# A change to a kernel

A Trainium2 kernel in raw Bass. Each change is traced through the code before it is run; then its result is given, and at the end why.

## The inputs

From the reference program:

~~~python
D_MODEL = 1024
BATCH = 1
SEQ = 256
DEPTH = 2
CHUNK = 64
N_BRANCH = 3
POOL_GROUPS = 4
POOL_GW = 128
POOL_W = POOL_GROUPS * POOL_GW
POOL_WINDOWS = (2, 4, 8, 16)
ML_HEADS = 4
ML_DH = 128
ML_W = ML_HEADS * ML_DH
CONV_W = 4
FOX_HEADS = 8
FOX_DH = 64
FOX_W = FOX_HEADS * FOX_DH
Q_BLOCK = 128
D_FF = 2816
N_EXPERTS = 8
TOP_K = 2
D_FF_EXPERT = 3584
MOE_BLOCK = 128
NORM_EPS = 1e-6
IN_SIZES = (POOL_W, ML_W, ML_W, ML_W, ML_W, ML_HEADS, ML_HEADS, FOX_W, FOX_W, FOX_W, FOX_HEADS, N_BRANCH * D_MODEL)
IN_W = sum(IN_SIZES)
N_DENSE = (DEPTH + 1) // 2
N_MOE = DEPTH // 2
DEPTH_2 = 1
HEAD_DIM = 64
RWKV_HEADS = 6
RWKV_W = RWKV_HEADS * HEAD_DIM
D_DECAY_LORA = 64
D_AAA_LORA = 64
D_GATE_LORA = 128
RWKV_SPLITS = (RWKV_W, RWKV_W, RWKV_W, D_DECAY_LORA, D_AAA_LORA, D_GATE_LORA)
RWKV_COLS = sum(RWKV_SPLITS)
GN_EPS = 64e-5
NSA_Q_HEADS = 6
NSA_KV_GROUPS = 2
NSA_Q_PER_KV = NSA_Q_HEADS // NSA_KV_GROUPS
NSA_W = NSA_Q_HEADS * HEAD_DIM
NSA_N_BRANCH = 3
CMP_LEN = 32
def setup_inputs(seed=0):
    out = dict(first_inputs(seed))
    for name, value in second_inputs(seed + 1).items():
        if name != "x":
            out[name + "_2"] = value
    return out
def setup_inputs(seed=0):
    import zlib
    import numpy as np
    out = dict(_drawn_inputs(seed))
    spreads = {}
    factors = {'ml_b_i': 64.0,
     'post_mix_norm_2': 3.577,
     'pre_ffn_norm_2': 3.566,
     'post_ffn_norm_2': 18.462,
     'rw_k_k_2': 27.071,
     'rw_k_a_2': 4.239,
     'rw_gn_w_2': 4.492,
     'rw_gn_b_2': 5.612,
     'cmp_pe_k_2': 64.0,
     'cmp_pe_v_2': 8.0,
     's5_lam_re_2': 64.0,
     's5_lam_im_2': 26.096,
     's5_log_dt_2': 27.136,
     's5_b_re_2': 37.088,
     's5_b_im_2': 36.808,
     's5_c_re_2': 35.6,
     's5_c_im_2': 36.2,
     'conv_b_2': 3.63,
     'ple_norm_2': 35.787}
    for name, (base, spread) in spreads.items():
        noise = np.random.default_rng([zlib.crc32(name.encode()), seed]).standard_normal(out[name].shape)
        drawn = base * np.exp(spread * noise) if base else spread * noise
        out[name] = __import__('jax').numpy.asarray(drawn.astype(out[name].dtype))
    for name, factor in factors.items():
        out[name] = (out[name] * factor).astype(out[name].dtype)
    return out
~~~

## The kernel

This version passes the check below. Parts that the changes do not touch are left out, as marked.

~~~python
from contextlib import ExitStack
import numpy as np
import concourse.bass as bass
from concourse import mybir
F32 = mybir.dt.float32
I32 = mybir.dt.int32
ALU = mybir.AluOpType
ACT = mybir.ActivationFunctionType
AX = mybir.AxisListType
P = 128
T = 256
TT = T // P
# ... lines 13 to 52 left out
class Machine:
# ... lines 54 to 67 left out
        self.rotation, self.rotated = list(range(self.slots)), 0
        self.loads, self.newest = [0] * SLOTS, [None] * SLOTS
        self.number = {}
        self.issued = 0
        self.used = 0
        self.owed = 0
        self.ahead = 10 ** 6
        self.ring = self.sb("ring", [P, SLOTS, SLAB])
        self.bank = [ctx.enter_context(nc.psum_tensor(f"bank{i}", [P, 512], F32)) for i in range(8)]
    def sb(self, name, shape, dt=F32, ctx=None):
        self.made = self.names.get(name, 0)
        self.names[name] = self.made + 1
        name = f"{name}_{self.made}" if self.made else name
        return (ctx or self.ctx).enter_context(self.nc.sbuf_tensor(name, shape, dt))
    def signals(self, n):
        got = self.pools[self.turn][self.taken:self.taken + n]
        self.taken += n
        assert len(got) == n, "more semaphores than a pool has"
        return [Signal(s) for s in got]
    def sem(self):
        return self.signals(1)[0].sem
    def clear_last(self, sp):
        for s in self.pools[1 - self.turn][:self.dirty[1 - self.turn]]:
            sp.sem_clear(s)
    def end_block(self):
        self.dirty[self.turn] = self.taken
        self.turn, self.taken = 1 - self.turn, 0
    def use_slots(self, slots):
        self.rotation, self.rotated = slots, 0
    def place(self, entry, slot):
        self.slot_of.append(slot)
        self.last_use.append(self.newest[slot])
        self.newest[slot] = len(self.plan)
        if entry:
            self.loads[slot] += 1
        self.load_no.append(self.loads[slot])
        self.plan.append(entry)
    def add_slab(self, key, src, kt, n):
        self.number[key] = len(self.plan)
        self.place((src, kt, n), self.rotation[self.rotated % len(self.rotation)])
        self.rotated += 1
    def hold(self, slot):
        self.place(None, slot)
    def slab_view(self, i):
        _, kt, n = self.plan[i]
        return self.ring[:, self.slot_of[i], 0:kt * n].rearrange("p (k n) -> p k n", k=kt)
    def issue(self, sp, upto):
        for i in range(self.issued, min(upto, len(self.plan))):
            if self.last_use[i] is not None and self.last_use[i] >= self.used:
                break
            if self.plan[i]:
                if self.last_use[i] is not None:
                    sp.wait_ge(self.slabs_used, self.last_use[i] + 1)
                sp.dma_start(self.slab_view(i), self.plan[i][0]).then_inc(self.slab_in[self.slot_of[i]], 16)
            self.issued = i + 1
    def prefetch(self, sp):
        self.issue(sp, self.ahead)
        self.clear_last(sp)
    def slab(self, pe, key):
        i = self.number[key]
        pe.wait_ge(self.slab_in[self.slot_of[i]], 16 * self.load_no[i])
        return self.slab_view(i)
    def done_with_slab(self):
        self.owed += 1
    def mm(self, pe, out, lhsT, rhs, start, stop, signal=None, **kw):
        ins = pe.matmul(out, lhsT, rhs, start=start, stop=stop, **kw)
        if signal is not None:
            signal.on(ins)
        elif self.owed:
            ins.then_inc(self.slabs_used, self.owed)
            self.used += self.owed
            self.owed = 0
        return ins
    def settle(self, pe, signal):
        pe.wait_ge(signal.sem, signal.n)
        if self.owed:
            pe.sem_inc(self.slabs_used, self.owed)
            self.used += self.owed
            self.owed = 0
def rows(w, c0, n):
# ... lines 148 to 164 stand in the diff
        w = a["w_in"][l]
        m.use_slots([2, 3, 0, 1] if l else [0, 1, 2, 3])
        for key, c in (("pool", C_POOL), ("mlq", C_MLQ), ("mlk", C_MLK), ("mlv", C_MLV), ("mlo", C_MLO),
                       ("fxq", C_FXQ), ("fxk", C_FXK), ("fxv", C_FXV)):
            m.add_slab((l, key), rows(w, c, 512), KD, 512)
        for kind, n, last in mlstm_units() + fox_units():
            if kind == "seven" and last == MIX_ORDER[-1] and MIX_SEVEN[n][0] == "gate":
                _, b, h = MIX_SEVEN[n]
                m.add_slab((l, "gate", b, h), rows(w, C_GATE + b * D + h * 512, 512), KD, 512)
            if kind == "br" and last == 3:
                b, h = n // 2, n % 2
                m.add_slab((l, "br", b, h), rows(a[("w_br_pool", "w_br_ml")[b]][l], h * 512, 512), 4, 512)
        for slot in (4, 5):
            m.hold(slot)
        for h in range(2):
            m.add_slab((l, "br", 2, h), rows(a["w_br_fox"][l], h * 512, 512), 4, 512)
        for h in range(2):
            m.add_slab((l, "out", h), rows(a["w_out"][l], h * 512, 512), KD, 512)
        m.use_slots([4, 5, 0, 1, 2, 3] if l else [4, 5, 2, 3, 0, 1])
        if l == 0:
            for s in range(0, D_FF, 512):
                n = min(512, D_FF - s)
                m.add_slab(("ffg", s), rows(a["ff_w_gate"][0], s, n), KD, n)
                m.add_slab(("ffu", s), rows(a["ff_w_up"][0], s, n), KD, n)
            for s in (512 * i for i in DOWN_ORDER):
                n = min(512, D_FF - s)
                m.add_slab(("ffd", s), a["ff_w_down"][0][s:s + n, :].rearrange("(k p) n -> p k n", p=P), n // P, D)
def plan_second(m):
    a = m.a
    w = a["w_in_2"][0]
    m.use_slots([0, 1, 2, 3, 2, 0, 1, 3, 0, 1])
    for key, c, n in (("kv", C2_KC, 512), ("k", 384, 384), ("lora", C2_WL, 256), ("q", C2_Q, 384), ("kw", C2_KW, 274),
                      ("r", 0, 384), ("v", 768, 384), ("s5", C2_S5, 256)):
        m.add_slab(("2", key), rows(w, c, n), KD, n)
    for slot in (2, 3, 4, 5):
        m.hold(slot)
    for h in range(2):
        m.add_slab(("2", "out", h), rows(a["w_out_2"][0], h * 512, 512), KD, 512)
    m.use_slots([2, 3, 4, 5, 0])
    for s in range(0, D_FF, 512):
        n = min(512, D_FF - s)
        m.add_slab(("2g", s), rows(a["w_up_2"][0], s, n), KD, n)
        m.add_slab(("2u", s), rows(a["w_up_2"][0], D_FF + s, n), KD, n)
    for s in (512 * i for i in DOWN_ORDER):
        n = min(512, D_FF - s)
        m.add_slab(("2d", s), a["w_down_2"][0][s:s + n, :].rearrange("(k p) n -> p k n", p=P), n // P, D)
    m.add_slab(("2", "ple"), a["w_ple_2"][0].rearrange("(k p) n -> p k n", p=P), 2, D)
    for h in range(2):
        m.add_slab(("2", "pgate", h), rows(a["w_ple_gate_2"][0], h * 512, 512), KD, 512)
PARAM_ROWS = [
    [("mix_norm_g", 0, 8), ("pool_scale", 0, 4), ("ml_conv_w", 0, 32), ("ml_norm_g", 0, 4), ("ffn_norm_g", 0, 8),
     ("mix_norm_g", 1, 8), ("pool_scale", 1, 4), ("ml_conv_w", 1, 32), ("ml_norm_g", 1, 4), ("ffn_norm_g", 1, 8),
     ("final_norm_g", None, 8)],
    [("pre_mix_norm_2", 0, 8), ("post_mix_norm_2", 0, 8), ("pre_ffn_norm_2", 0, 8), ("post_ffn_norm_2", 0, 8),
     ("ple_norm_2", 0, 8), ("shift_mu_2", 0, 11), ("rw_w0_2", 0, 3), ("rw_a0_2", 0, 3), ("rw_k_k_2", 0, 3),
     ("rw_k_a_2", 0, 3), ("rw_r_k_2", 0, 3), ("rw_gn_w_2", 0, 3), ("rw_gn_b_2", 0, 3),
     ("s5_lam_re_2", 0, 8), ("s5_lam_im_2", 0, 8), ("s5_d_2", 0, 2), ("conv_b_2", 0, 22), ("cmp_pe_k_2", 0, 16)],
    [("conv_w_2", 0, 128)],
    [("conv_w_2", 128, 4), ("conv_b_2", 22, 22), ("cmp_pe_v_2", 0, 16)],
]
def flat(ap):
    if len(ap.shape) == 1:
        return ap
    if len(ap.shape) == 2:
        return ap.rearrange("a b -> (a b)")
    return ap.rearrange("a b c -> (a b c)")
def param_source(a, name, at, n):
    if name in ("conv_w_2", "conv_b_2"):
        v = flat(a[name])
        return v[at * P:(at + n) * P].rearrange("(r p) -> r p", p=P)
    v = flat(a[name]) if at is None else flat(a[name][at])
    return v.rearrange("(r p) -> r p", p=P)
def setup(m):
    nc, a = m.nc, m.a
    m.xT = m.sb("xT", [P, KD, T])
    m.hT = m.sb("hT", [P, KD, T])
    m.ident = m.sb("ident", [P, P])
    m.ones = m.sb("ones", [P, P])
    m.pair_ones = m.sb("pair_ones", [P, P])
    m.dist = m.sb("dist", [P, 384])
# ... lines 245 to 576 left out
class Filler:
# ... lines 578 to 584 left out
    def start(self, units):
        self.units, self.made, self.moved = units, 0, 0
        self.first = min(n for kind, n, _ in units if kind == "seven")
        self.ready, self.out, self.t, self.added = self.m.signals(4)
    def count_at(self, n, p):
        return self.units.index(("seven", n, p)) + 1
# ... lines 591 to 610 left out
    def make(self, pe, count):
        for _ in range(count):
# ... lines 613 to 616 left out
            if kind == "br":
                self.branch(pe, ps, n, p)
# ... lines 619 to 621 left out
    def branch(self, pe, ps, i, c):
        m, b, h = self.m, i // 2, i % 2
        w = m.slab(pe, (self.l, "br", b, h))
        for k in range(4):
            m.mm(pe, ps, w[:, k, c * P:(c + 1) * P], self.ys[b][:, k, :], k == 0, k == 3, self.ready if k == 3 else None)
        if c == 3:
            m.done_with_slab()
# ... lines 629 to 645 left out
    def move(self, act, count):
        for _ in range(count):
# ... lines 648 to 653 left out
            elif p in (2, 5, 3):
# ... lines 655 to 666 left out
    def sum_weights(self, v, k, n):
        if n > self.first:
            v.wait_ge(self.ready.sem, self.count_at(n - 1, 4))
        self.m.slab(v, self.key(n))
        k.step(self.weights(n).make4(v), self.t)
        if n + 1 < len(MIX_SEVEN):
            self.sum_early(v, k, n + 1, self.t)
    def add_00(self, v, k, n):
        v.wait_ge(self.out.sem, self.count_at(n, 2))
        to = self.quarter(n, 0, 0)
        k.step(v.tensor_tensor(to, to, self.shaped(n, self.copy[2]), ALU.add), self.added)
    def add_rest(self, v, k, n):
        v.wait_ge(self.out.sem, self.count_at(n, 3))
        for p, t in ((3, 0), (5, 1)):
            to = self.quarter(n, 1, t)
            k.step(v.tensor_tensor(to, to, self.shaped(n, self.copy[p]), ALU.add), self.added)
# ... lines 683 to 696 left out
        fill = Filler(m, l, fk, fv, logits, (y_pool, y_ml), br)
# ... lines 698 to 848 left out
                for n, j in ((4, 0), (8, 1)):
                    ins = v.tensor_scalar(ex[0:n, j, :], ex[0:n, j, :], 1.0, None, ALU.add)
                plus_ready.on(ins)
                taps(2, 4)
                v.wait_ge(one_in.sem, 1)
                v.wait_ge(ln_ready.sem, 2)
                for f, n, j in ((gf[:], 4, 0), (ff[0:8, :], 8, 1)):
                    k.step(v.scalar_tensor_tensor(out=f, in0=f, scalar=0.0, in1=ab[0:n, j, :], op0=ALU.min,
                                                  op1=ALU.subtract))
                    k.step(v.tensor_copy(ex[0:n, j, :], f))
                    k.step(v.tensor_tensor_scan(f, one[0:n, :], ex[0:n, j, :], 0.0, ALU.mult, ALU.add))
                k.step(v.tensor_tensor(gi[:], gi[:], gf[:], ALU.subtract))
                k.step(v.tensor_scalar(ff[0:8, :], ff[0:8, :], -1.0, None, ALU.mult))
                v.wait_ge(pool_ready.sem, 1)
                for g in range(4):
                    v.tensor_scalar(y_pool[:, g, :], half(5 + g // 2, g % 2), par(m, "pool_scale", l, g), None, ALU.mult)
                v.wait_ge(pair_ready.sem, 4)
                v.tensor_scalar(of_head(1)[:, 2:4, :], m.bank[0][64:128].rearrange("p (c n) -> p c n", c=2), FOX_DH ** -0.5, None,
                                ALU.mult)
            @block.sync
            def _(sp):
                m.prefetch(sp)
        m.end_block()
def mlstm(m, l, ctx, qk, mv, mo, gi, gf, y_ml, fill):
    nc = m.nc
    sb = lambda name, shape: m.sb(f"{name}_{l}", shape, ctx=ctx)
    M = sb("run_max", [P, T])
    FM = sb("f_plus_m", [P, T])
    GT = sb("G_col", [P, TT, 4])
    E = sb("ml_E", [P, 2, 384])
    W = sb("ml_W", [P, 2, 384])
    Pm = sb("ml_P", [P, 2, 384])
    floor, h = (m.ring[:, SLOTS - 1, i * 512:(i + 1) * 512].rearrange("p (b n) -> p b n", b=2) for i in range(2))
    sq, den, rs = E[:, :, 0:T], W[:, :, 0:T], Pm[:, :, 0:T]
    vchain, achain, stats, gt_ready, gt_out, bc_ready, e_ready, w_ready, qk_ready, p_ready, nd_ready, h_ready, sq_ready, \
        ms_ready, rs_ready, floor_ready, den_ready, head_out, rows_zero, gchain = m.signals(20)
    fill.start(mlstm_units())
    first, second, a, b_, c, d = 0, 1, 2, 3, 4, 5
    shares = lambda i, place: MLSTM_SHARES[place if place < 2 else 4 * i + place]
    with nc.Block() as block:
        @block.vector
        def _(v):
            k = Engine(v, vchain.sem)
            def exponents(i):
                b = i % 2
                v.wait_ge(bc_ready.sem, i + 1)
                neg = m.bank[0 + b][:, 0:T]
                v.scalar_tensor_tensor(out=E[:, b, 0:T], in0=neg, scalar=-1.0, in1=m.kmask[:, 0:T], op0=ALU.mult, op1=ALU.add)
                k.step(v.scalar_tensor_tensor(out=E[:, b, T:384], in0=neg[:, P:T], scalar=-1.0, in1=m.kmask[:, T:384],
                                              op0=ALU.mult, op1=ALU.add), e_ready)
            def weigh(i):
                b = i % 2
                v.wait_ge(w_ready.sem, i + 1)
                v.wait_ge(qk_ready.sem, i + 1)
                k.step(v.scalar_tensor_tensor(out=Pm[:, b, :], in0=m.bank[2 + b][:, 0:384], scalar=ML_DH ** -0.5,
                                              in1=W[:, b, :], op0=ALU.mult, op1=ALU.mult), p_ready)
            def divide(i):
                b = i % 2
                v.wait_ge(den_ready.sem, i + 1)
                k.step(v.tensor_tensor(den[:, b, :], den[:, b, :], floor[:, b, :], ALU.max))
                k.step(v.reciprocal(den[:, b, :], den[:, b, :]))
                k.step(v.tensor_tensor(h[:, b, :], m.bank[4 + b][:, 0:T], den[:, b, :], ALU.mult), h_ready)
            def norm(i):
                b = i % 2
                v.wait_ge(rs_ready.sem, i + 1)
                k.step(v.reciprocal(rs[:, b, :], rs[:, b, :]))
                k.step(v.scalar_tensor_tensor(out=h[:, b, :], in0=h[:, b, :], scalar=par(m, "ml_norm_g", l, i),
                                              in1=rs[:, b, :], op0=ALU.mult, op1=ALU.mult))
                k.step(v.tensor_tensor(y_ml[:, i, :], h[:, b, :], mo[:, i, :], ALU.mult), head_out)
            v.wait_ge(rows_zero.sem, 2)
            k.step(v.tensor_tensor_scan(M[0:4, :], gi[:], gi[:], 0.0, ALU.max, ALU.max))
            k.step(v.tensor_tensor(FM[0:4, :], gf[:], M[0:4, :], ALU.add), stats)
            v.wait_ge(gt_ready.sem, 1)
            k.step(v.tensor_copy(GT[:], m.bank[0][:, 0:8].rearrange("p (t h) -> p t h", t=TT)), gt_out)
            exponents(0)
            exponents(1)
            weigh(0)
            weigh(1)
            fill.sum_weights(v, k, 0)
            for i in range(ML_HEADS):
# ... lines 929 to 954 stand in the diff
            for x in (M, FM):
                k.step(g.memset(x[:], 0.0), rows_zero)
        @block.scalar
        def _(act):
            def weights(i):
                b = i % 2
                act.wait_ge(e_ready.sem, i + 1)
                act.activation(floor[:, b, :], m.bank[0 + b][:, T:2 * T], ACT.Exp, scale=-1.0).then_inc(floor_ready.sem, 1)
                act.activation(W[:, b, 0:T], E[:, b, 0:T], ACT.Exp, bias=GT[:, 0, i:i + 1])
                act.activation(W[:, b, T:384], E[:, b, T:384], ACT.Exp, bias=GT[:, 1, i:i + 1]).then_inc(w_ready.sem, 1)
            fill.move(act, shares(0, first))
            act.wait_ge(gt_out.sem, 1)
            weights(0)
            weights(1)
            fill.move(act, shares(0, second))
            for i in range(ML_HEADS):
                b = i % 2
                act.wait_ge(nd_ready.sem, i + 1)
                act.activation(den[:, b, :], m.bank[4 + b][:, T:2 * T], ACT.Abs).then_inc(den_ready.sem, 1)
                fill.move(act, shares(i, a))
                act.wait_ge(h_ready.sem, i + 1)
                act.activation(sq[:, b, :], h[:, b, :], ACT.Square).then_inc(sq_ready.sem, 1)
                fill.move(act, shares(i, b_))
                act.wait_ge(ms_ready.sem, i + 1)
                act.activation(rs[:, b, :], m.bank[b][:, 0:T], ACT.Sqrt, scale=1.0 / ML_DH,
                               bias=m.eps[:, 0:1]).then_inc(rs_ready.sem, 1)
                fill.move(act, shares(i, c))
                if i + 1 < ML_HEADS:
                    fill.move(act, shares(i, d))
                if i + 2 < ML_HEADS:
                    act.wait_ge(head_out.sem, i + 1)
                    weights(i + 2)
        @block.tensor
        def _(pe):
            fill.make(pe, shares(0, first))
            pe.wait_ge(stats.sem, 1)
            for t in range(TT):
                ins = pe.transpose(m.bank[0][:, 4 * t:4 * t + 4], gi[:, t * P:(t + 1) * P], m.ident[0:4, 0:4])
            ins.then_inc(gt_ready.sem, 1)
            pe.wait_ge(gt_out.sem, 1)
            def scores(i):
                b = i % 2
                if i >= 2:
                    pe.wait_ge(head_out.sem, i - 1)
                pe.matmul(m.bank[0 + b][:, 0:T], m.onehot[:, i, :], M[:], start=True, stop=True)
                pe.matmul(m.bank[0 + b][:, T:2 * T], m.onehot[:, i, :], FM[:], start=True, stop=True).then_inc(bc_ready.sem, 1)
                pe.matmul(m.bank[2 + b][:, 0:T], qk[:, 4 + i, 0:P], qk[:, i, :], start=True, stop=True)
                pe.matmul(m.bank[2 + b][:, T:384], qk[:, 4 + i, P:T], qk[:, i, P:T], start=True, stop=True).then_inc(qk_ready.sem, 1)
            scores(0)
            scores(1)
            fill.make(pe, shares(0, second))
            for i in range(ML_HEADS):
                b = i % 2
                pe.wait_ge(p_ready.sem, i + 1)
                for o, w0, w1 in ((0, mv[:, 0, i * P:(i + 1) * P], mv[:, 1, i * P:(i + 1) * P]), (T, m.ones[:], m.ones[:])):
                    pe.matmul(m.bank[4 + b][:, o:o + T], w0, Pm[:, b, 0:T], start=True, stop=True)
                    ins = pe.matmul(m.bank[4 + b][:, o + P:o + T], w1, Pm[:, b, T:384], start=False, stop=True,
                                    skip_group_check=True)
                ins.then_inc(nd_ready.sem, 1)
                fill.make(pe, shares(i, a))
                fill.make(pe, shares(i, b_))
                pe.wait_ge(sq_ready.sem, i + 1)
                pe.matmul(m.bank[b][:, 0:T], m.ones[:], sq[:, b, :], start=True, stop=True).then_inc(ms_ready.sem, 1)
                fill.make(pe, shares(i, c))
                if i + 1 < ML_HEADS:
                    fill.make(pe, shares(i, d))
                if i + 2 < ML_HEADS:
                    scores(i + 2)
        @block.sync
        def _(sp):
            m.prefetch(sp)
    m.end_block()
def attention(m, name, ctx, heads, put, fill=None, early=None):
    nc = m.nc
    n = len(heads)
    S = m.sb(f"S_{name}", [P, 2, 384], ctx=ctx)
    X, PT = (m.ring[:, SLOTS - 1, c:c + 768].rearrange("p (a n) -> p a n", a=2) for c in (0, 3072))
    mx = m.sb(f"mx_{name}", [P, 2, 2], ctx=ctx)
    sm = m.sb(f"sm_{name}", [P, 2, 2], ctx=ctx)
    sc_ready, vchain, s_ready, max_ready, x_ready, p_ready, pt_ready, pt_out, o_ready, o_out = m.signals(10)
    if fill:
        fill.start(fox_units())
    if early:
        early.start()
    share = [FOX_FIRST[i] + FOX_SECOND[i] for i in range(FOX_HEADS)]
    with nc.Block() as block:
        @block.tensor
        def _(pe):
            def scores(i):
                q, k = heads[i]["q"], heads[i]["k"]
                b = i % 2
                if i >= 2:
                    pe.wait_ge(s_ready.sem, i - 1)
                row = heads[i].get("row")
                for t, (c, s) in enumerate(((0, P), (P, T))):
                    ins = pe.matmul(m.bank[b][:, c:c + s], q[:, t * P:(t + 1) * P], k[:, 0:s], start=True, stop=row is None)
                    if row is not None:
                        ins = pe.matmul(m.bank[b][:, c:c + s], row[0], row[1][:, 0:s], start=False, stop=True)
                ins.then_inc(sc_ready.sem, 1)
            if fill:
                fill.make(pe, FOX_LEAD)
            scores(0)
            for i in range(n):
                b = i % 2
                for j in range(FOX_FIRST[i] + 1 if fill else 1):
                    if j == (1 if fill and i == 0 else 0) and i + 1 < n:
                        scores(i + 1)
                    if j < (FOX_FIRST[i] if fill else 0):
                        fill.make(pe, 1)
                pe.wait_ge(p_ready.sem, i + 1)
                if i >= 2:
                    pe.wait_ge(pt_out.sem, i - 1)
                pe.transpose(m.bank[2 + b][:, 0:P], X[:, b, 0:P], m.ident[:])
                pe.transpose(m.bank[2 + b][:, P:T], X[:, b, P:T], m.ident[:])
                pe.transpose(m.bank[2 + b][:, T:384], X[:, b, T:384], m.ident[:]).then_inc(pt_ready.sem, 1)
                if fill:
                    fill.make(pe, FOX_SECOND[i])
                pe.wait_ge(pt_out.sem, i + 1)
                o = m.bank[4 + (i // 2) % 2]
                c = T * (i % 2)
                if i >= 4 and i % 2 == 0:
                    pe.wait_ge(o_out.sem, i - 2)
                pe.matmul(o[:, c:c + T], heads[i]["v"][:, 0, :], PT[:, b, 0:T], start=i % 2 == 0, stop=True, skip_group_check=True)
                pe.matmul(o[:, c + P:c + T], heads[i]["v"][:, 1, :], PT[:, b, T:384], start=False, stop=True,
                          skip_group_check=True).then_inc(o_ready.sem, 1)
            if early:
                stay_awake(m, pe, 0, 4)
        @block.vector
        def _(v):
            k = Engine(v, vchain.sem)
            def soften(i):
                b = i % 2
                v.wait_ge(sc_ready.sem, i + 1)
                if i >= 2:
                    v.wait_ge(x_ready.sem, 2 * (i - 1))
                k.step(v.scalar_tensor_tensor(out=S[:, b, :], in0=heads[i]["mask"][:], scalar=-heads[i]["slope"],
                                              in1=m.bank[b][:, 0:384], op0=ALU.mult, op1=ALU.add), s_ready)
                v.tensor_reduce(mx[:, b, 0:1], S[:, b, 0:P], AX.X, ALU.max, negate=True)
                k.step(v.tensor_reduce(mx[:, b, 1:2], S[:, b, P:384], AX.X, ALU.max, negate=True), max_ready)
            soften(0)
            for i in range(n):
                b = i % 2
                if i + 1 < n:
                    soften(i + 1)
                v.wait_ge(x_ready.sem, 2 * (i + 1))
                k.step(v.reciprocal(sm[:, b, :], sm[:, b, :]))
                v.tensor_scalar(X[:, b, 0:P], X[:, b, 0:P], sm[:, b, 0:1], None, ALU.mult)
                k.step(v.tensor_scalar(X[:, b, P:384], X[:, b, P:384], sm[:, b, 1:2], None, ALU.mult), p_ready)
                v.wait_ge(pt_ready.sem, i + 1)
                if i >= 2:
# ... lines 1105 to 1118 stand in the diff
                    v.wait_ge(o_ready.sem, i + 1)
                    for h in range(2):
                        r = slice(64 * h, 64 * h + 64)
                        o_out.on(put(v, i // 2, r, m.bank[4 + (i // 2) % 2][r, h * T:(h + 1) * T]))
                    v.wait_ge(o_out.sem, i + 1)
        if early:
            @block.gpsimd
            def _(g):
                early.weigh(g)
        @block.scalar
        def _(act):
            if fill:
                fill.move(act, FOX_LEAD)
            for i in range(n):
                b = i % 2
                act.wait_ge(max_ready.sem, i + 1)
                if i >= 2:
                    act.wait_ge(pt_ready.sem, i - 1)
                act.activation(X[:, b, 0:P], S[:, b, 0:P], ACT.Exp, bias=mx[:, b, 0:1],
                               accum_out=sm[:, b, 0:1]).then_inc(x_ready.sem, 1)
                act.activation(X[:, b, P:384], S[:, b, P:384], ACT.Exp, bias=mx[:, b, 1:2],
                               accum_out=sm[:, b, 1:2]).then_inc(x_ready.sem, 1)
                if fill and i:
                    fill.move(act, share[i - 1])
            for j in range(share[n - 1] if fill else 0):
                fill.move(act, 1)
                if early and j < 3:
                    early.gate(act, j)
        @block.sync
        def _(sp):
            m.prefetch(sp)
    m.end_block()
def gate_of(gates, h, b):
    return gates[(3 * h + b) // 2][:, (3 * h + b) % 2 * 4:(3 * h + b) % 2 * 4 + 4, :]
class Router:
    def __init__(self, m):
        spare = m.ring[:, SLOTS - 1, :]
        self.w = spare[:, 768:1024].rearrange("p (k n) -> p k n", k=KD)
        self.count, self.fold = spare[:, 3840:3872], spare[:, 3872:3904]
        self.sq = spare[:, 1024:1024 + KD * T].rearrange("p (k n) -> p k n", k=KD)
        self.lg = spare[:, 3072:3088].rearrange("p (t e) -> p t e", t=TT)
        self.r = spare[:, 3088:3090]
        self.idle = spare[:, 3090:3091]
    def clear(self, g, k):
        k.step(g.memset(self.w, 0.0))
        k.step(g.memset(self.count, 0.0))
        k.step(g.memset(self.count[:, N_EXPERTS:N_EXPERTS + 1], 1.0))
class Early:
    def __init__(self, m, gates, br, router=None):
        self.m, self.gates, self.br, self.router = m, gates, br, router
    def start(self):
        self.sig_ready, self.chain = self.m.signals(2)
    def gate(self, act, b):
        x = gate_of(self.gates, 0, b)
        self.sig_ready.on(act.activation(x, x, ACT.Sigmoid))
    def weigh(self, g):
        k = Engine(g, self.chain.sem)
        if self.router:
            self.router.clear(g, k)
        self.gated(g, k, slice(0, 2))
    def gated(self, eng, k, tiles):
        merged, ml = (x[:, tiles, :] for x in self.br)
        eng.wait_ge(self.sig_ready.sem, 1)
        k.step(eng.tensor_tensor(merged, merged, gate_of(self.gates, 0, 0)[:, tiles, :], ALU.mult))
        eng.wait_ge(self.sig_ready.sem, 2)
        k.step(eng.tensor_tensor(ml, ml, gate_of(self.gates, 0, 1)[:, tiles, :], ALU.mult))
        k.step(eng.tensor_tensor(merged, merged, ml, ALU.add))
def merge(m, l, ctx, y_fox, gates, br, router):
    merged, ml = br
    tmp = m.sb(f"gated_{l}", [P, 2, T], ctx=ctx)
    br_ready, sig_ready, br_out, ml_out, vchain, tile_done, pair_ready = m.signals(7)
    added, sq_done, xg_done, sums_ready, part_out, tok_ready, root_ready, turned = m.signals(8)
    part_sums = m.sb(f"part_sums_{l}", [P, T], ctx=ctx) if router else None
    with m.nc.Block() as block:
        @block.tensor
        def _(pe):
            def sums(q):
                if q == 0:
                    pe.wait_ge(m.load_in[3], 16)
                pe.wait_ge(xg_done.sem, 2 * q + 2)
# ... lines 1199 to 1354 left out
def gated_ffn(m, name, norm, l, keys, conv=None, post=None, extra=None, spare=None):
# ... lines 1356 to 1368 left out
    with ExitStack() as ctx:
# ... lines 1370 to 1404 left out
        with nc.Block() as block:
# ... lines 1406 to 1512 left out
            def _(act_e):
# ... lines 1514 to 1560 left out
                for c in range(KD if post else 0):
                    act_e.wait_ge(x_ready.sem, c // 2 + 1)
                    act_e.activation(xg[:, c, :], m.xT[:, c, :], ACT.Copy, scale=par(m, norm, l, c)).then_inc(xg_ready.sem, 1)
# ... lines 1564 to 1573 left out
                for g in range(NG + 1):
# ... lines 1575 to 1579 left out
                    elif g:
# ... lines 1581 to 1634 left out
            def _(v):
# ... lines 1636 to 1673 left out
                def down_sums(j):
# ... lines 1675 to 1677 left out
                    elif j:
# ... lines 1679 to 1740 left out
                for g in range(NG):
# ... lines 1742 to 1748 left out
                    elif g and conv:
# ... lines 1750 to 1754 left out
                    elif g:
# ... lines 1756 to 2492 left out
class Second:
    ORDER = (("kv", 5), ("swap", 3), ("k", 3), ("lora", 2), ("norm", 3), ("q", 3), ("kw", 4), ("up", 9), ("r0", 1),
# ... lines 2495 to 2530 left out
    def project(self):
# ... lines 2532 to 2547 left out
        with ExitStack() as ctx:
# ... lines 2549 to 2561 left out
            with m.nc.Block() as block:
# ... lines 2563 to 2768 left out
                def _(v):
# ... lines 2770 to 2812 left out
                    moved(v, "norm", 3)
# ... lines 2814 to 2905 left out
    def attend(self):
# ... lines 2907 to 2923 left out
        with ExitStack() as ctx:
# ... lines 2925 to 2936 left out
            with m.nc.Block() as block:
                @block.tensor
                def _(pe):
# ... lines 2940 to 2981 left out
                    def late_round(n):
# ... lines 2983 to 2987 left out
                        elif n <= 3:
# ... lines 2989 to 2991 left out
                        elif n <= 5:
# ... lines 2993 to 3706 left out
~~~

## The check

Each version is built for the chip and then run in the instruction-level simulator with its race detector on. The run must end, and the outputs must be finite and agree with the reference within bounds. A version can fail by a data race, a semaphore race, a deadlock, NaN or inf, wrong values, a read of memory that it has not written, or a refusal by the build. The simulator fills memory that was never written with NaN and refuses most reads of bytes that still belong to an earlier tile.

## Change 1, to the kernel above

~~~diff
--- before.py
+++ after.py
@@ -148,17 +148,17 @@
     return w[:, c0:c0 + n].rearrange("(k p) n -> p k n", p=P)
 MIX_ORDER = (1, 2, 6, 5, 7, 3, 4)
 MIX_SEVEN = (("fxk",), ("fxv",)) + tuple(("gate", b, h) for h in range(2) for b in range(3))
-MIX_LATER = 5
-MLSTM_SHARES = (2,) * 16 + (3,)
+MIX_LATER = 6
+MLSTM_SHARES = (2, 3) + (3, 2, 3, 2) * 3 + (2, 2, 3)
 FOX_LEAD = 2
 FOX_FIRST = (3,) * 8
-FOX_SECOND = (2, 2, 2, 1, 1, 1, 1, 1)
+FOX_SECOND = (1, 1, 0, 1, 0, 1, 0, 0)
 def mlstm_units():
     return [("seven", n, p) for n in range(MIX_LATER) for p in MIX_ORDER]
 def fox_units():
     branch = lambda i: [("br", i, c) for c in range(4)]
     seven = lambda n: [("seven", n, p) for p in MIX_ORDER]
-    return branch(0) + seven(5) + branch(1) + seven(6) + branch(2) + seven(7) + branch(3)
+    return branch(0) + seven(6) + branch(1) + seven(7) + branch(2) + branch(3)
 def plan_slabs(m):
     a = m.a
     for l in range(2):
@@ -929,26 +929,33 @@
                 divide(i)
                 if 2 <= i + 1 < ML_HEADS:
                     weigh(i + 1)
-                if i < 2:
-                    fill.add_00(v, k, i)
+                if i == 0:
+                    fill.add_00(v, k, 0)
                 elif i == 2:
-                    fill.add_rest(v, k, 2)
-                else:
-                    fill.add_rest(v, k, 3)
-                    fill.sum_weights(v, k, 4)
-                norm(i)
-                if i < 2:
-                    fill.add_rest(v, k, i)
-                    fill.sum_weights(v, k, i + 1)
-                    exponents(i + 2)
-                if i == 1:
-                    fill.add_00(v, k, 2)
-                elif i == 2:
-                    fill.sum_weights(v, k, 3)
                     fill.add_00(v, k, 3)
                 elif i == 3:
                     fill.add_00(v, k, 4)
                     fill.add_rest(v, k, 4)
+                    fill.sum_weights(v, k, 5)
+                norm(i)
+                if i == 0:
+                    fill.add_rest(v, k, 0)
+                if i < 2:
+                    fill.sum_weights(v, k, i + 1)
+                    exponents(i + 2)
+                if i == 0:
+                    fill.add_00(v, k, 1)
+                    fill.add_rest(v, k, 1)
+                elif i == 1:
+                    fill.add_00(v, k, 2)
+                    fill.add_rest(v, k, 2)
+                    fill.sum_weights(v, k, 3)
+                elif i == 2:
+                    fill.add_rest(v, k, 3)
+                    fill.sum_weights(v, k, 4)
+                elif i == 3:
+                    fill.add_00(v, k, 5)
+                    fill.add_rest(v, k, 5)
         @block.gpsimd
         def _(g):
             k = Engine(g, gchain.sem)
@@ -1105,14 +1112,14 @@
                     v.wait_ge(o_ready.sem, i - 1)
                 k.step(v.tensor_copy(PT[:, b, :], m.bank[2 + b][:, 0:384]), pt_out)
                 if fill:
-                    if i in (0, 2, 4):
-                        if i == 4:
-                            fill.add_rest(v, k, 6)
-                        fill.sum_weights(v, k, 5 + i // 2)
-                    elif i in (1, 3, 5):
-                        fill.add_00(v, k, 5 + i // 2)
-                    if i in (1, 6):
-                        fill.add_rest(v, k, 5 if i == 1 else 7)
+                    if i == 0:
+                        fill.sum_weights(v, k, 6)
+                    elif i in (1, 4):
+                        fill.add_00(v, k, 6 if i == 1 else 7)
+                    elif i in (2, 5):
+                        fill.add_rest(v, k, 6 if i == 2 else 7)
+                        if i == 2:
+                            fill.sum_weights(v, k, 7)
                 if early and i == n - 1:
                     early.gated(v, k, slice(2, 4))
                 if i % 2 == 1:
~~~

### Trace

1. Hunks in order.
   - `MIX_LATER` goes from 5 to 6, so `mlstm_units()` carries products 0 to 5. `MLSTM_SHARES`, `FOX_SECOND` and `fox_units()` change with it. The slab order in `plan_slabs` follows, and so do the counts on `ready`, `out`, `t` and `added`.
   - The vector loop of `mlstm` moves `add_00`, `add_rest` and `sum_weights` around `norm` and `exponents`.
   - The vector loop of `attention` now handles products 6 and 7 only.

2. Do the shares match the units?
   - `mlstm`: 6 × 7 = 42 units. Shares: 2+3, then 3 × 10, then 2+2+3, which is 42 in 17 entries. `4 * i + place` reaches 4·3+4 = 16, the last entry.
   - Fox: 16 + 14 = 30 units. Shares: 2 + 24 + 4 = 30. `share[7]` is 3, so `early.gate` still gets j = 0, 1, 2.
   - Both sums agree.

3. Slabs in layer 0 (rotation 0, 1, 2, 3).
   - Plan numbers: 6 fxk, 7 fxv, 8 to 11 products 2 to 5 (slots 0, 1, 2, 3), 12 br(0,0) slot 0, 13 product 6 slot 1, 14 br(0,1) slot 2, 15 product 7 slot 3, 16 and 17 br(1,0) and br(1,1) in slots 0 and 1.
   - Plan order equals unit order. Product 7 waits for plan 11 (`slabs_used` 12), which can be released as fox matmuls begin. If the `mlstm` prefetch breaks there, fox's `m.prefetch(sp)` issues it. No cycle shows among the slabs.

4. Fox order.
   - Unit counts: (6,2) is 6, (6,3) is 10, (6,4) is 11, (7,2) is 17, (7,3) is 21.
   - The PE has made 6 units after head 0, 10 after head 1, 13 after head 2, 17 after head 3, 20 after head 4, 24 after head 5.
   - The vector engine needs 6 at i=1, then 10 and 11 at i=2, 17 at i=4, 21 at i=5. At i=5, count 21 is made before the PE's last `pt_out` wait of that head. ACT moves `share[i-1]` only after head i's exponentials: 17 moves come at i=4 and 24 at i=6. For count 21 at vector i=5, ACT must reach its i=6 batch, needing `max_ready` 7 and `pt_ready` 5. `soften(6)` runs at the start of vector i=5, before `add_rest`. That wait is met.

5. `mlstm` unit indices (from 0) per stage.
   - first 0–1, second 2–4.
   - Head 0: a 5–7, b 8–9, c 10–12, d 13–14.
   - Head 1: a 15–17, b 18–19, c 20–22, d 23–24.
   - Head 2: a 25–27, b 28–29, c 30–32, d 33–34. Head 3: a 35–36, b 37–38, c 39–41.
   - Product n at order position q has index 7n+q, so (n,2) is 7n+1.

6. Who frees the copy buffer? `add_00` reads `self.copy[2]`, which is indexed by p and not by n, so every product uses one buffer. `add_00` signals `self.added`. The branch `elif p in (2, 5, 3)` of `move` is left out, but a move of (n+1,2) into that buffer is safe only after `add_00(n)`. With three `added` steps per product, that is a value of 3n+1. The old order put `add_00(1)` before `norm(1)`, where ACT moved index 15, (2,2), in stage b. This fits that wait.

7. Head 0 of the new order. Index 8, (1,2), moves in stage b and needs `add_00(0)`, which the vector engine does before `norm(0)`: met. Index 10, (1,5), moves in stage c after the square root, and `add_rest(0)` follows `norm(0)`: met. Index 15 moves in head 1's stage a and needs `add_00(1)`, which stands after `exponents(2)`. That needs `scores(2)`, which follows PE index 14. Index 14 shares a bank with nothing past index 12 under two-bank turns, and index 12 moves without `add_00(1)`. Head 0 goes through.

8. Head 1, the same question for index 22, which is (3,2) and moves in stage c.
   - It needs `add_00(2)`, `added` 7. In the new vector code the order is `norm(1)`, `fill.sum_weights(v, k, 2)`, `exponents(3)`, then `fill.add_00(v, k, 2)`.
   - `exponents(3)` begins with `v.wait_ge(bc_ready.sem, i + 1)`, value 4. The fourth increment comes from `scores(3)`.
   - On the PE, `scores(i + 2)` with i=1 follows `fill.make(pe, shares(i, c))` and `fill.make(pe, shares(i, d))`, so it follows indices 23, (3,6), and 24, (3,5).

9. Can the PE make index 24 while index 22 is unmoved? Banks 0 to 5 are taken in `mlstm` (`0 + b`, `2 + b`, `4 + b`), leaving banks 6 and 7. The bank choice is in unprinted lines. The printed adds fit the seven-product scheme: 1, 6, 7, 4 running on one bank and 2, 5, 3 on the other, so (3,5) reuses the bank of (3,2). Simple alternation gives the same reuse. Splitting a bank in halves would have TensorE write it while ScalarE reads it, which the Trainium skill's PSUM page names a collision. So index 24 must wait for `out` 23, the move of index 22.

10. The cycle.
   - ACT in head 1 stage c holds at index 22, waiting for `added` 7.
   - The vector engine stands in `exponents(3)`, waiting for `bc_ready` 4 ahead of `add_00(2)`.
   - The PE holds at index 24, waiting for `out` 23, ahead of `scores(3)`.
   - `head_out` 2 is already given by `norm(1)`, so nothing else releases any of them.
   - In the old version the cumulative share after head 1 was 20, so index 22 fell in head 2's stage b, after `scores(3)`. The new shares pull it three stages forward while `add_00(2)` stays behind `exponents(3)`.

11. Remaining places. Index 29, (4,2), moves in head 2's stage b, and `add_00(3)` stands before `norm(2)`: met. Index 36, (5,2), needs `add_00(4)`, which follows `divide(3)` and needs only the earlier index 29: met. The stall is confined to head 1.

12. Weighing. Counts, slabs and fox order hold. The three-way wait in head 1 depends on no timing; it rests on two unprinted waits that the single `copy[2]` and the two free banks call for. Were the copy wait absent, ACT would overwrite `copy[2]` before `add_00(2)` reads it, which is less likely. The forecast is a hang in `mlstm` of layer 0.

Verdict before the run: it deadlocks (chance of passing: 7 in 100).

### Result

The version deadlocked.

~~~text
DeadlockException: Deadlock detected!
simulate(): machine quiescent with 9 timeline(s) still parked — deadlock:
  The program has branches, so an instruction said to be still to come may never run.
  Core 0: PE is stuck at I-1393 (EventSemaphore, just before kernel.py:133): phase1_21 (Sem198) is 22 and must be >= 23. DVE I-15033 (Reciprocal, kernel.py:2791) would add 1, but comes 1206 instructions after I-909, where DVE is stuck; 100 more instructions would add to it.
  Core 0: ACT is stuck at I-1095 (Activation, kernel.py:657): phase1_23 (Sem200) is 6 and must be >= 7. DVE I-913 (TensorTensor, kernel.py:677) would add 1, but comes 3 instructions after I-909, where DVE is stuck; 37 more instructions would add to it.
  Core 0: PL is stuck at I-1629 (EventSemaphore, just before kernel.py:1189): barrier_Pool_Activation_PE_DVE_SP_gather (Sem96) is 0 and must be >= 4. DVE I-1624 (Drain, just before kernel.py:1097) would add 1, but comes 59 instructions after I-909, where DVE is stuck; 59 more instructions would add to it.
  Core 0: SP is stuck at I-1595 (DMACopy, kernel.py:121): slabs_used (Sem107) is 9 and must be >= 10. PE I-1443 (Matmult, kernel.py:133) would add 1, but comes 44 instructions after I-1393, where PE is stuck; 253 more instructions would add to it.
  Core 0: DVE is stuck at I-909 (TensorSca
~~~

## Trying a fix

Steps 8 to 10 found it: ACT waits for `added` 7, phase1_23 at 6; PE waits for `out` 23, phase1_21 at 22; DVE, its line cut, is likely in `exponents(3)`. The repair must run `add_00(2)` first; `out` 16 is already available after `norm(1)`.

~~~diff
--- before.py
+++ after.py
@@ -943,4 +943,6 @@
                 if i < 2:
                     fill.sum_weights(v, k, i + 1)
+                    if i == 1:
+                        fill.add_00(v, k, 2)
                     exponents(i + 2)
                 if i == 0:
@@ -948,5 +950,4 @@
                     fill.add_rest(v, k, 1)
                 elif i == 1:
-                    fill.add_00(v, k, 2)
                     fill.add_rest(v, k, 2)
                     fill.sum_weights(v, k, 3)
~~~

`add_00(2)` needs only index 15, moved in head 1 stage a. It raises `added` to 7, so index 22 moves, PE makes index 24 and `scores(3)` follows. `add_rest(2)` keeps its place and the `added` order is unchanged. No semaphore or space is added. The remaining risk is a fault in the fox block, where unprinted waits of `sum_early` meet smaller shares; the printed counts there agree, so passing is more likely. Chance of passing: 77 in 100.

The patched version passed the check.

The patched version passed, so the check found no second fault behind this one, in the fox block included; it was not run on a chip. The patch cures the fault and keeps every share of the change. It gives up only that `exponents(3)` may start before `add_00(2)`. The forecast's waits of `sum_early` were a guess at left-out lines. No printed place needs the same mend, and no run tested each hunk alone.

## Why change 1 failed

The rule comes from the code: each engine runs its stream in order, so a step that frees a buffer must not stand behind a wait that the blocked engines still have to meet.

Before the change, the shares through head 1 summed to 20, so index 22 moved in head 2's stage b, after `scores(3)`. That placing made `add_00(2)` behind `exponents(3)` safe.

The Trainium skill's page on debugging hangs lists unsatisfiable semaphore waits as a cause, so a chip would hang too.

The trace in hindsight. The forecast of a deadlock was right. Steps 8 to 10 decided it, and they hold.

The counts agree on a recount: 42 `mlstm` units over 17 shares and 30 fox units.

Steps 6 and 9 rested on left-out lines, the copy wait in `move` and the bank choice. The message bears out a wait on `added` and one on `out`; the two-bank turn stays inferred. The printed message breaks off before it names the wait of DVE, but the patch moves only `add_00(2)` ahead of `exponents(3)`, and its pass bears out that DVE stood there. The message does not name layer 0, which step 12 forecast. The patched version supports step 11, that head 1 was the only stall.

To carry over. When work on several in-order engines is re-split or reordered, take each buffer-reuse wait and check that the step freeing the buffer does not stand behind a wait whose signal comes only after the point where the engines are blocked.
